# MoE expert loop: the work of narrow (64-row) experts interleaved with wide experts, with a reordered expert list and a re-divided PSUM budget

A Trainium2 kernel in Tile, reviewed for correctness before it was run.

## The reference

~~~python
import math
import jax, jax.numpy as jnp
from jax import lax
import numpy as np
D_MODEL = 1024
BATCH = 1
SEQ = 256
DEPTH = 2
CHUNK = 64
Q_BLOCK = 128
RMS_EPS = 1e-6
CONV_WIDTH = 4
MLA_HEADS = 4
MLA_NOPE = 128
MLA_ROPE = 64
MLA_V = 128
MLA_QK_DIM = MLA_NOPE + MLA_ROPE
MLA_Q_RANK = 512
MLA_KV_RANK = 256
MLA_WIDTH = MLA_HEADS * MLA_V
MLA_SCALE = MLA_QK_DIM ** -0.5
ROPE_THETA = 10000.0
LRU_WIDTH = 512
LRU_BLOCKS = 8
LRU_BLOCK = LRU_WIDTH // LRU_BLOCKS
LRU_C = 8.0
GDN_HEADS = 4
GDN_DK = 128
GDN_DV = 128
GDN_WIDTH = GDN_HEADS * GDN_DV
D_MIX = MLA_WIDTH + LRU_WIDTH + GDN_WIDTH
IN_WIDTHS = (MLA_Q_RANK, MLA_KV_RANK, MLA_ROPE, LRU_WIDTH, LRU_WIDTH, GDN_HEADS * GDN_DK, GDN_HEADS * GDN_DK, GDN_WIDTH, GDN_WIDTH, GDN_HEADS, GDN_HEADS)
D_IN = sum(IN_WIDTHS)
D_FF_DENSE = 2816
N_EXPERTS = 8
TOP_K = 2
D_FF_EXPERT = 3584
N_DENSE = (DEPTH + 1) // 2
N_MOE = DEPTH // 2
kernel_name = "hybrid_mla_rglru_gdn_moe_trunk"
def rmsnorm(x, gain):
    xf = x.astype(jnp.float32)
    y = xf * lax.rsqrt(jnp.mean(xf * xf, axis=-1, keepdims=True) + RMS_EPS)
    return (y * gain.astype(jnp.float32)).astype(x.dtype)
def l2norm(x):
    return x * lax.rsqrt(jnp.sum(x * x, axis=-1, keepdims=True) + RMS_EPS)
def causal_depthwise_conv(x, w):
    c = x.shape[-1]
    return lax.conv_general_dilated(x, w[:, None, :].astype(x.dtype), window_strides=(1,), padding=[(w.shape[0] - 1, 0)], dimension_numbers=('NWC', 'WIO', 'NWC'), feature_group_count=c)
def rope_tables(positions):
    inv_freq = ROPE_THETA ** (-jnp.arange(0, MLA_ROPE, 2, dtype=jnp.float32) / MLA_ROPE)
    ang = positions.astype(jnp.float32)[..., None] * inv_freq
    return jnp.cos(ang), jnp.sin(ang)
def apply_rope(x, cos, sin):
    half = x.shape[-1] // 2
    x1 = x[..., :half].astype(jnp.float32)
    x2 = x[..., half:].astype(jnp.float32)
    c = cos[:, :, None, :]
    s = sin[:, :, None, :]
    return jnp.concatenate([x1 * c - x2 * s, x2 * c + x1 * s], axis=-1).astype(x.dtype)
def chunk_causal_attention(q, k, v):
    b, s, h, dqk = q.shape
    n_blocks = s // Q_BLOCK
    q_blocks = jnp.moveaxis(q.reshape(b, n_blocks, Q_BLOCK, h, dqk), 1, 0)
    key_chunk = jnp.arange(s) // CHUNK
    def one_block(args):
        blk, q_blk = args
        scores = jnp.einsum('bqhd,bkhd->bhqk', q_blk, k, preferred_element_type=jnp.float32) * MLA_SCALE
        q_chunk = (blk * Q_BLOCK + jnp.arange(Q_BLOCK)) // CHUNK
        visible = q_chunk[:, None] >= key_chunk[None, :]
        probs = jax.nn.softmax(jnp.where(visible, scores, -jnp.inf), axis=-1)
        return jnp.einsum('bhqk,bkhd->bqhd', probs.astype(v.dtype), v)
    out = lax.map(one_block, (jnp.arange(n_blocks), q_blocks))
    return jnp.moveaxis(out, 0, 1).reshape(b, s, h, v.shape[-1])
def mla_mixer(c_q, c_kv, k_rope, cos, sin, q_norm, w_uq, kv_norm, w_ukv, q_head_norm, k_head_norm, out_norm):
    b, s, _ = c_q.shape
    q = (rmsnorm(c_q, q_norm) @ w_uq).reshape(b, s, MLA_HEADS, MLA_QK_DIM)
    kv = (rmsnorm(c_kv, kv_norm) @ w_ukv).reshape(b, s, MLA_HEADS, MLA_NOPE + MLA_V)
    k_nope, v = kv[..., :MLA_NOPE], kv[..., MLA_NOPE:]
    k_pe = jnp.broadcast_to(k_rope[:, :, None, :], (b, s, MLA_HEADS, MLA_ROPE))
    k = jnp.concatenate([k_nope, k_pe], axis=-1)
    q = rmsnorm(q, q_head_norm)
    k = rmsnorm(k, k_head_norm)
    q = jnp.concatenate([q[..., :MLA_NOPE], apply_rope(q[..., MLA_NOPE:], cos, sin)], axis=-1)
    k = jnp.concatenate([k[..., :MLA_NOPE], apply_rope(k[..., MLA_NOPE:], cos, sin)], axis=-1)
    o = chunk_causal_attention(q, k, v)
    return rmsnorm(o.reshape(b, s, MLA_WIDTH), out_norm)
def linear_recurrence(a, u):
    def combine(left, right):
        a_l, b_l = left
        a_r, b_r = right
        return a_l * a_r, a_r * b_l + b_r
    _, h = lax.associative_scan(combine, (a, u), axis=1)
    return h
def rglru_mixer(x_in, gate_in, conv_w, conv_b, w_a, b_a, w_x, b_x, lam, out_norm):
    b, s, _ = x_in.shape
    xc = (causal_depthwise_conv(x_in, conv_w) + conv_b).astype(jnp.float32)
    xg = xc.reshape(b, s, LRU_BLOCKS, LRU_BLOCK)
    r = jax.nn.sigmoid(jnp.einsum('bsgi,gij->bsgj', xg, w_a.astype(jnp.float32)).reshape(b, s, LRU_WIDTH) + b_a.astype(jnp.float32))
    i = jax.nn.sigmoid(jnp.einsum('bsgi,gij->bsgj', xg, w_x.astype(jnp.float32)).reshape(b, s, LRU_WIDTH) + b_x.astype(jnp.float32))
    log_a = -LRU_C * r * jax.nn.softplus(-lam.astype(jnp.float32))
    a = jnp.exp(log_a)
    u = jnp.sqrt(-jnp.expm1(2.0 * log_a)) * (i * xc)
    h = linear_recurrence(a, u)
    y = h * jax.nn.gelu(gate_in.astype(jnp.float32))
    return rmsnorm(y, out_norm).astype(x_in.dtype)
def chunk_gated_delta_rule(q, k, v, g, beta):
    b, s, h, dk = q.shape
    dv = v.shape[-1]
    nc = s // CHUNK
    def to_chunks(t):
        return jnp.moveaxis(t.reshape((b, nc, CHUNK) + t.shape[2:]), 3, 1)
    q, k, v, g, beta = map(to_chunks, (q * dk ** -0.5, k, v, g, beta))
    g = jnp.cumsum(g, axis=-1)
    idx = jnp.arange(CHUNK)
    causal = idx[:, None] >= idx[None, :]
    strict = idx[:, None] > idx[None, :]
    gdiff = g[..., :, None] - g[..., None, :]
    decay = jnp.where(causal, jnp.exp(jnp.where(causal, gdiff, 0.0)), 0.0)
    k_beta = k * beta[..., None]
    a_low = jnp.where(strict, jnp.einsum('bhncd,bhnsd->bhncs', k_beta, k) * decay, 0.0)
    rhs = jnp.concatenate([v * beta[..., None], k_beta * jnp.exp(g)[..., None]], axis=-1)
    sol = lax.linalg.triangular_solve(a_low, rhs, left_side=True, lower=True, unit_diagonal=True)
    u, w = sol[..., :dv], sol[..., dv:]
    attn_intra = jnp.einsum('bhncd,bhnsd->bhncs', q, k) * decay
    q_decayed = q * jnp.exp(g)[..., None]
    k_to_end = k * jnp.exp(g[..., -1:] - g)[..., None]
    chunk_decay = jnp.exp(g[..., -1])
    def step(state, inp):
        u_c, w_c, qd_c, att_c, ke_c, dec_c = inp
        v_new = u_c - jnp.einsum('bhcd,bhde->bhce', w_c, state)
        o_c = jnp.einsum('bhcd,bhde->bhce', qd_c, state) + jnp.einsum('bhcs,bhse->bhce', att_c, v_new)
        state = state * dec_c[..., None, None] + jnp.einsum('bhcd,bhce->bhde', ke_c, v_new)
        return state, o_c
    xs = tuple(jnp.moveaxis(t, 2, 0) for t in (u, w, q_decayed, attn_intra, k_to_end, chunk_decay))
    _, o = lax.scan(step, jnp.zeros((b, h, dk, dv), jnp.float32), xs)
    return jnp.transpose(jnp.moveaxis(o, 0, 2), (0, 2, 3, 1, 4)).reshape(b, s, h, dv)
def gdn_mixer(q_in, k_in, v_in, z_in, a_in, b_in, conv_w, a_log, dt_bias, out_norm):
    bsz, s, _ = q_in.shape
    qkv = jax.nn.silu(causal_depthwise_conv(jnp.concatenate([q_in, k_in, v_in], axis=-1), conv_w)).astype(jnp.float32)
    qd = GDN_HEADS * GDN_DK
    q = l2norm(qkv[..., :qd].reshape(bsz, s, GDN_HEADS, GDN_DK))
    k = l2norm(qkv[..., qd:2 * qd].reshape(bsz, s, GDN_HEADS, GDN_DK))
    v = qkv[..., 2 * qd:].reshape(bsz, s, GDN_HEADS, GDN_DV)
    beta = jax.nn.sigmoid(b_in.astype(jnp.float32))
    g = -jnp.exp(a_log.astype(jnp.float32)) * jax.nn.softplus(a_in.astype(jnp.float32) + dt_bias.astype(jnp.float32))
    o = chunk_gated_delta_rule(q, k, v, g, beta)
    z = z_in.astype(jnp.float32).reshape(bsz, s, GDN_HEADS, GDN_DV)
    o = rmsnorm(o, out_norm) * jax.nn.silu(z)
    return o.reshape(bsz, s, GDN_WIDTH).astype(q_in.dtype)
def swiglu(h, w_gate, w_up, w_down):
    return (jax.nn.silu(h @ w_gate) * (h @ w_up)) @ w_down
def moe_swiglu(h, router_w, w_gate, w_up, w_down):
    b, s, d = h.shape
    t = h.reshape(b * s, d)
    logits = (t @ router_w).astype(jnp.float32)
    top_val, top_idx = lax.top_k(logits, TOP_K)
    gates = jax.nn.softmax(top_val, axis=-1)
    combine = jnp.sum(jax.nn.one_hot(top_idx, N_EXPERTS, dtype=jnp.float32) * gates[..., None], axis=1)
    out = jnp.zeros_like(t)
    for e in range(N_EXPERTS):
        out = out + combine[:, e:e + 1].astype(t.dtype) * swiglu(t, w_gate[e], w_up[e], w_down[e])
    return out.reshape(b, s, d)
def setup_inputs(seed: int = 0) -> dict:
    key = jax.random.key(seed)
    ks = list(jax.random.split(key, 48))
    def nk():
        return ks.pop()
    def nrm(shape, scale):
        return scale * jax.random.normal(nk(), shape, jnp.float32)
    def gain(shape):
        return 1.0 + 0.02 * jax.random.normal(nk(), shape, jnp.float32)
    L = DEPTH
    x = jax.random.normal(nk(), (BATCH, SEQ, D_MODEL), jnp.float32)
    steps = jax.random.randint(nk(), (BATCH, SEQ), 1, 3, dtype=jnp.int32)
    offset = jax.random.randint(nk(), (BATCH, 1), 0, 4096, dtype=jnp.int32)
    positions = offset + jnp.cumsum(steps, axis=1, dtype=jnp.int32) - steps[:, :1]
    u_lam = jax.random.uniform(nk(), (L, LRU_WIDTH), jnp.float32, 0.9, 0.999)
    a0 = u_lam ** (1.0 / LRU_C)
    lru_lambda = jnp.log(a0) - jnp.log1p(-a0)
    dt = jnp.exp(jax.random.uniform(nk(), (L, GDN_HEADS), jnp.float32, math.log(1e-3), math.log(1e-1)))
    gdn_dt_bias = dt + jnp.log(-jnp.expm1(-dt))
    gdn_a_log = jnp.log(jax.random.uniform(nk(), (L, GDN_HEADS), jnp.float32, 1.0, 16.0))
    return {
        'x': x,
        'positions': positions,
        'mix_norm': gain((L, D_MODEL)),
        'w_in': nrm((L, D_MODEL, D_IN), D_MODEL ** -0.5),
        'mla_q_norm': gain((L, MLA_Q_RANK)),
        'mla_w_uq': nrm((L, MLA_Q_RANK, MLA_HEADS * MLA_QK_DIM), MLA_Q_RANK ** -0.5),
        'mla_kv_norm': gain((L, MLA_KV_RANK)),
        'mla_w_ukv': nrm((L, MLA_KV_RANK, MLA_HEADS * (MLA_NOPE + MLA_V)), MLA_KV_RANK ** -0.5),
        'mla_q_head_norm': gain((L, MLA_QK_DIM)),
        'mla_k_head_norm': gain((L, MLA_QK_DIM)),
        'mla_out_norm': gain((L, MLA_WIDTH)),
        'lru_conv_w': nrm((L, CONV_WIDTH, LRU_WIDTH), CONV_WIDTH ** -0.5),
        'lru_conv_b': nrm((L, LRU_WIDTH), 0.02),
        'lru_w_a': nrm((L, LRU_BLOCKS, LRU_BLOCK, LRU_BLOCK), LRU_BLOCK ** -0.5),
        'lru_b_a': nrm((L, LRU_WIDTH), 0.02),
        'lru_w_x': nrm((L, LRU_BLOCKS, LRU_BLOCK, LRU_BLOCK), LRU_BLOCK ** -0.5),
        'lru_b_x': nrm((L, LRU_WIDTH), 0.02),
        'lru_lambda': lru_lambda,
        'lru_out_norm': gain((L, LRU_WIDTH)),
        'gdn_conv_w': nrm((L, CONV_WIDTH, 2 * GDN_HEADS * GDN_DK + GDN_WIDTH), CONV_WIDTH ** -0.5),
        'gdn_a_log': gdn_a_log,
        'gdn_dt_bias': gdn_dt_bias,
        'gdn_out_norm': gain((L, GDN_DV)),
        'w_out': nrm((L, D_MIX, D_MODEL), D_MIX ** -0.5),
        'ffn_norm': gain((L, D_MODEL)),
        'dense_w_gate': nrm((N_DENSE, D_MODEL, D_FF_DENSE), D_MODEL ** -0.5),
        'dense_w_up': nrm((N_DENSE, D_MODEL, D_FF_DENSE), D_MODEL ** -0.5),
        'dense_w_down': nrm((N_DENSE, D_FF_DENSE, D_MODEL), D_FF_DENSE ** -0.5),
        'router_w': nrm((N_MOE, D_MODEL, N_EXPERTS), D_MODEL ** -0.5),
        'moe_w_gate': nrm((N_MOE, N_EXPERTS, D_MODEL, D_FF_EXPERT), D_MODEL ** -0.5),
        'moe_w_up': nrm((N_MOE, N_EXPERTS, D_MODEL, D_FF_EXPERT), D_MODEL ** -0.5),
        'moe_w_down': nrm((N_MOE, N_EXPERTS, D_FF_EXPERT, D_MODEL), D_FF_EXPERT ** -0.5),
    }
def reference(x, positions, mix_norm, w_in, mla_q_norm, mla_w_uq, mla_kv_norm, mla_w_ukv, mla_q_head_norm, mla_k_head_norm, mla_out_norm, lru_conv_w, lru_conv_b, lru_w_a, lru_b_a, lru_w_x, lru_b_x, lru_lambda, lru_out_norm, gdn_conv_w, gdn_a_log, gdn_dt_bias, gdn_out_norm, w_out, ffn_norm, dense_w_gate, dense_w_up, dense_w_down, router_w, moe_w_gate, moe_w_up, moe_w_down):
    cos, sin = rope_tables(positions)
    split_at = tuple(int(v) for v in np.cumsum(IN_WIDTHS)[:-1])
    for layer in range(DEPTH):
        h = rmsnorm(x, mix_norm[layer])
        (c_q, c_kv, k_rope, lru_x, lru_gate, g_q, g_k, g_v, g_z, g_a, g_b) = jnp.split(h @ w_in[layer], split_at, axis=-1)
        y_mla = mla_mixer(c_q, c_kv, k_rope, cos, sin, mla_q_norm[layer], mla_w_uq[layer], mla_kv_norm[layer], mla_w_ukv[layer], mla_q_head_norm[layer], mla_k_head_norm[layer], mla_out_norm[layer])
        y_lru = rglru_mixer(lru_x, lru_gate, lru_conv_w[layer], lru_conv_b[layer], lru_w_a[layer], lru_b_a[layer], lru_w_x[layer], lru_b_x[layer], lru_lambda[layer], lru_out_norm[layer])
        y_gdn = gdn_mixer(g_q, g_k, g_v, g_z, g_a, g_b, gdn_conv_w[layer], gdn_a_log[layer], gdn_dt_bias[layer], gdn_out_norm[layer])
        x = x + jnp.concatenate([y_mla, y_lru, y_gdn], axis=-1) @ w_out[layer]
        h = rmsnorm(x, ffn_norm[layer])
        if layer % 2 == 0:
            x = x + swiglu(h, dense_w_gate[layer // 2], dense_w_up[layer // 2], dense_w_down[layer // 2])
        else:
            x = x + moe_swiglu(h, router_w[layer // 2], moe_w_gate[layer // 2], moe_w_up[layer // 2], moe_w_down[layer // 2])
    return x
_drawn_inputs = setup_inputs
def setup_inputs(seed=0):
    import zlib
    import numpy as np
    out = dict(_drawn_inputs(seed))
    spreads = {}
    factors = {'mla_k_head_norm': 3.228, 'lru_b_a': 4.76, 'lru_b_x': 8.0}
    for name, (base, spread) in spreads.items():
        noise = np.random.default_rng([zlib.crc32(name.encode()), seed]).standard_normal(out[name].shape)
        drawn = base * np.exp(spread * noise) if base else spread * noise
        out[name] = __import__('jax').numpy.asarray(drawn.astype(out[name].dtype))
    for name, factor in factors.items():
        out[name] = (out[name] * factor).astype(out[name].dtype)
    return out
~~~

## The kernel before

This version passed the check below.

Parts that the change does not touch are left out, as marked.

~~~python
from contextlib import ExitStack
import numpy as np
import concourse.bass as bass
import concourse.tile as tile
from concourse import mybir
F32 = mybir.dt.float32
F32R = mybir.dt.float32r
BF16 = mybir.dt.bfloat16
I32 = mybir.dt.int32
AF = mybir.ActivationFunctionType
ALU = mybir.AluOpType
AX = mybir.AxisListType
PSUM = bass.MemoryType.PSUM
P = 128
D = 1024
S = 256
NT = S // P
KD = D // P
DEPTH = 2
EPS = 1e-6
NEG = -1.0e30
HEADS = 4
SCALE = 192.0 ** -0.5
DK_SCALE = 128.0 ** -0.5
FF = 2816
KF = FF // P
NE = 8
FE = 3584
NG = FE // 512
KE = FE // P
RAW = 5
RAW2 = 5
AHEAD = 1
FREE = 2
ON_ACT = {
# ... lines 36 to 38 left out
HEAD = ("q", "h", "h")
HLSEQ = "aaabaaa"
RP = 4
PLAN = {
    0: """
        stats! gdn_in stats stats gdn_in! gdn_in gdn_in! gdn_in! gdn_in! gdn_in gdn_in gdn_in gdn_in! gdn_in
        gdn_in gdn_in! gdn_in! gdn_in gdn_in prm misc gdn_in misc gdn_in gdn_in gdn gdn gdn gdn! gdn gdn!
        gdn! gdn gdn gdn setup lru_in gdn! gdn gdn gdn gdn gdn! gdn! gdn! lru_in gdn gdn lru_in lru_in! gdn!
        lru_in! gdn! lru_out lru_in! lru_in lru_out lru_in lru_out lru_out! gdn! lru_in gdn mla_in lru_out
        gdn! mla_in lru_out mla_in lru_out mla_in! mla_in mla_qkv! mla_in mla_qkv! mla_in! attn mla_qkv!
        mla_in mla_in! mla_qkv mla_qkv! mla_qkv! mla_qkv mla_qkv mla_qkv zgate mla_qkv! mla_qkv mla_qkv
        mla_qkv mla_qkv! mla_qkv attn attn attn! mla_qkv mla_qkv! attn! gdn_out! attn! attn attn zgate
        zgate! zgate! zgate wo1! attn! attn! wo1 attn! gdn_out! gdn_out! free wo1! attn! wo1 wo0 wo0 wo0!
        wo0 wo2 wo1 wo2 wo2! wo0 wo2 wo2
    """.split(),
    1: """
        gdn_in! stats stats gdn_in stats! gdn_in gdn_in! gdn_in gdn_in gdn_in! gdn_in! gdn_in gdn_in gdn_in!
        gdn_in gdn_in gdn_in gdn_in gdn_in gdn_in! gdn_in! prm! misc gdn_in lru_in misc gdn gdn gdn! gdn!
        lru_in gdn gdn gdn! gdn! gdn gdn! gdn! gdn lru_in gdn! gdn! gdn! lru_in gdn lru_in! gdn! gdn gdn gdn
        lru_in gdn gdn! lru_in gdn! gdn! gdn! lru_in lru_out lru_out! lru_out lru_in lru_out mla_in! mla_in!
        lru_out lru_out lru_out! mla_in attn! mla_in! mla_in mla_in! mla_qkv mla_in mla_qkv! mla_qkv! mla_in
        mla_in mla_qkv mla_qkv mla_qkv mla_qkv mla_qkv zgate mla_qkv! mla_qkv mla_qkv mla_qkv mla_qkv!
        mla_qkv! mla_qkv mla_qkv attn attn! attn attn! mla_qkv attn! zgate attn attn! zgate attn! attn zgate
        zgate wo1 attn gdn_out! wo1 gdn_out! gdn_out wo1 attn! wo1 wo0 wo0 wo0 wo0 wo2! wo2 wo1 wo2! free
        wo2 wo0 wo2
    """.split(),
}
HL2 = 3
HL = 3
LATE = 4
HP = P // 2
NARROW = 3
ORDER = (None, 0, 3, 4, 1, 5, 6, 2)
YB = 6
PRM = [
    ("mixg", 8), ("ffng", 8), ("qng", 4), ("kvng", 2), ("lcw", 16), ("lcb", 4), ("lba", 4), ("lbx", 4),
    ("log", 4), ("gcw", 48), ("gog", 1), ("qhn", 1), ("khn", 1), ("qhr", 64), ("khr", 64), ("alog", 4),
    ("dtb", 4), ("mog", 512), ("wa", 512), ("wx", 512),
]
CST = [
    ("ident", 128), ("tri", 128), ("suf", 128), ("neg", 128), ("lev", 5 * 32), ("id32", 32), ("iota", 128), ("ifreq", 32),
    ("before", 64), ("lam", 8), ("rw", 64),
]
def _offsets(spec):
    o, r = {}, 0
    for n, w in spec:
        o[n] = (r, w)
        r += w
    return o, r
PRM_OFF, NPRM = _offsets(PRM)
NPRM_A = PRM_OFF["mog"][0]
CST_OFF, NCST = _offsets(CST)
def body(tc, A, out, layers=DEPTH):
    nc = tc.nc
    V, SC, G, SY = nc.vector, nc.scalar, nc.gpsimd, nc.sync
    keep = tc.keep_in_program_order
    pinned = [False]
    class Ordered:
        def _emit(self, f, *a, **k):
            i = f(*a, **k)
            if pinned[0]:
                pinned[0] = False
                keep(i)
            return i
        def matmul(self, *a, **k):
# ... lines 104 to 106 left out
    T = Ordered()
# ... lines 108 to 112 left out
    def mk(pool, shape, dt, tag):
        return pool.tile(shape, dt, tag=tag, name=nm(tag))
    with top:
        cpool = top.enter_context(tc.tile_pool(name="cpool", bufs=1))
        rawp = top.enter_context(tc.tile_pool(name="rawp", bufs=RAW))
        hlp = top.enter_context(tc.tile_pool(name="hlp", bufs=HL))
        yp = top.enter_context(tc.tile_pool(name="yp", bufs=YB))
        small = top.enter_context(tc.tile_pool(name="small", bufs=2))
        xp = top.enter_context(tc.tile_pool(name="xp", bufs=1))
        psum = top.enter_context(ExitStack())
        pgd = psum.enter_context(tc.tile_pool(name="pgd", bufs=3, space=PSUM))
        ptp = psum.enter_context(tc.tile_pool(name="ptp", bufs=2, space=PSUM))
        pmm = psum.enter_context(tc.tile_pool(name="pmm", bufs=3, space=PSUM))
# ... lines 126 to 153 left out
        def rsqrt_into(dst, src, scale, eps):
            n = list(src.shape)
            V.tensor_scalar(dst, src, scale, eps, ALU.mult, ALU.add)
            G.tensor_tensor(out=dst, in0=dst, in1=mhalf[:, 0:1].to_broadcast(n) if len(n) == 2 else
                            mhalf[:, 0:1].unsqueeze(2).to_broadcast(n), op=ALU.pow)
        def softplus_into(dst, x, n):
# ... lines 160 to 178 left out
        def open_raw2():
            raw2 = top.enter_context(tc.tile_pool(name="raw2", bufs=RAW2))
            hl2.append(top.enter_context(tc.tile_pool(name="hl2", bufs=HL2)))
# ... lines 182 to 186 left out
        def ht_tile(tag):
            return gp[-1].tile([P, 512], F32R, tag=tag, name=nm(tag), bufs=2)
        def load(src, n=2048, halves=False):
            kind = head.pop(0) if head else "r"
            if kind != "r":
                if kind == "h":
                    bufs = [mk(hl2[0], [P, 1024], F32R, x) for x in "hl"]
                elif kind == "y":
                    bufs = [mk(yp, [P, 1024], F32R, "y") for _ in range(2)]
                else:
                    bufs = [ht_tile(x) for _ in range(2) for x in ("hth", "htl")]
                w = n // len(bufs)
                bufs = [b.bitcast(F32) for b in bufs]
                for q, b in enumerate(bufs):
                    SY.dma_start(b, src[:, w * q:w * q + w])
                m = len(bufs) // 2
                return [bufs[:m], bufs[m:]]
            pool, tag = raw_pools[rawi[0] % len(raw_pools)]
            rawi[0] += 1
            t = mk(pool, [P, 2048], F32, tag)
            if rawi[0] == 1 or halves:
# ... lines 208 to 210 left out
                SY.dma_start(t[:, n // 2:n], src[:, n // 2:])
            else:
                SY.dma_start(t[:, :n], src)
            return [[t[:, q:min(q + 1024, n)]] for q in range(0, n, 1024)]
        def split(pieces):
            n = sum(w.shape[1] for w in pieces)
            pool = hl_pools[hli[0] % len(hl_pools)]
            hli[0] += 1
            h = mk(pool, [P, 1024], F32R, "h")
            lo = mk(pool, [P, 1024], F32R, "l")
            at = 0
            for w in pieces:
                c = slice(at, at + w.shape[1])
                at += w.shape[1]
                SC.activation(h[:, c], w, AF.Copy)
                V.tensor_tensor(out=lo[:, c], in0=w, in1=h[:, c].bitcast(F32), op=ALU.subtract)
            return h[:, :n], lo[:, :n]
        def chunk(src, nk, cols, halves=False):
            parts = []
            for half in early.pop() if early else load(src, nk * cols, halves):
                h, lo = split(half)
                kn = h.shape[1] // cols
# ... lines 233 to 240 left out
        def proj_steps(parts, xh, xl, pool, tag):
            ps = mk(pool, [P, 2, S], F32, tag)
            n = len(parts)
            for k, (h, lo) in enumerate(parts):
                if k == n // 2:
# ... lines 246 to 265 left out
        def setup():
# ... lines 267 to 272 left out
            ang = small.tile([P, NT, 32], F32, tag="ang", name="ang", bufs=1)
# ... lines 274 to 280 left out
            k = small.tile([P, NT, 32], F32, tag="rk", name="rk", bufs=1)
# ... lines 282 to 286 left out
            cosa = small.tile([P, NT, 32], F32, tag="cosa", name="cosa", bufs=1)
# ... lines 288 to 310 left out
        def token_stats(sqv, nk, scale, rtok, rbc, ps_pool, ps_tag, to_sbuf=True):
            red = small.tile([P, S], F32, tag="red", name=nm("red"), bufs=1)
# ... lines 313 to 322 left out
            for t in range(NT):
                T.matmul(psb[:, t * P:(t + 1) * P], lhsT=rtok[:, t:t + 1].to_broadcast([P, P]), rhs=ident,
                         start=True, stop=True)
            if not to_sbuf:
                return psb[:, :S]
            SC.activation(rbc, psb[:, :S], AF.Copy)
# ... lines 329 to 331 left out
        def mixer(l):
            with ExitStack() as st:
                st_m = st.enter_context(ExitStack())
                mp = st_m.enter_context(tc.tile_pool(name=f"mix{l}", bufs=1))
                def b2k(shape=None, tag="g2k", dt=F32, bufs=8):
                    return mp.tile(shape or [P, 4, P], dt, tag=tag, name=nm(tag), bufs=bufs)
                def yhl(tag):
                    return mk(yp, [P, 1024], F32R, "y").rearrange("p (k t) -> p k t", k=4)
                def m4k(tag="m4k", dt=F32, shape=None, bufs=9):
                    return mp.tile(shape or [P, 4, S], dt, tag=tag, name=nm(tag), bufs=bufs)
                def on_act(site):
                    return site in ON_ACT[l]
                def copy(site, dst, src, scale=None):
                    if on_act(site):
                        SC.activation(dst, src, AF.Copy, scale=1.0 if scale is None else scale)
                    elif scale is None:
                        V.tensor_copy(dst, src)
                    else:
                        V.tensor_scalar_mul(dst, src, scale)
                def by_head(site, dst, src, factor):
                    if on_act(site):
                        for h in range(HEADS):
                            SC.activation(dst[:, h], src[:, h], AF.Copy, scale=factor[:, h:h + 1])
                    else:
                        V.tensor_tensor(out=dst, in0=src, in1=bc(factor, list(dst.shape), 2), op=ALU.mult)
                def head_squares(site, dst, sq, src):
                    if on_act(site):
                        for h in range(HEADS):
                            SC.activation(sq[:, h], src[:, h], AF.Square, accum_out=dst[:, h:h + 1])
                    else:
                        SC.activation(sq, src, AF.Square)
                        V.tensor_reduce(out=dst, in_=sq, axis=AX.X, op=ALU.add)
# ... lines 364 to 378 left out
                def conv4(cb, co, wname, blk0, bias=None):
                    w = R(l, wname)
                    for b in range(2):
                        c0 = (blk0 + b) * 4
                        SC.activation(co[:, b], cb[:, b, 0:S], AF.Identity, scale=w[:, c0:c0 + 1],
                                      bias=0.0 if bias is None else bias[:, blk0 + b:blk0 + b + 1])
                        for j in range(1, 4):
                            V.scalar_tensor_tensor(co[:, b], cb[:, b, j:j + S], w[:, c0 + j:c0 + j + 1],
# ... lines 387 to 431 left out
                def gdn_in():
# ... lines 433 to 437 left out
                    for i in range(6):
                        ps = yield from w_in(i)
                        cb = mp.tile([P, 2, S + 3], F32, tag="cb", name=nm("cb"), bufs=2)
# ... lines 441 to 444 left out
                        if i < 4:
# ... lines 446 to 451 left out
                            sums(i, sq)
                        else:
                            t = b2k([P, 2, S], "v2k", bufs=2)
                            SC.activation(t, co, AF.Silu)
# ... lines 456 to 458 left out
                def gdn():
# ... lines 460 to 501 left out
                    AA = [aad[:, 0], aad[:, 1], aao]
# ... lines 503 to 514 left out
                    NS = NT * HEADS
# ... lines 516 to 518 left out
                    def nbm(m):
                        t = mp.tile([P, NS, 32], F32, tag="nbm", name=nm("nbm"), bufs=2)
# ... lines 521 to 527 left out
                    def small_t(tag, dt=F32):
                        return mp.tile([P, NS, 32], dt, tag=tag, name=nm(tag), bufs=1)
# ... lines 530 to 722 left out
                def mla_qkv():
# ... lines 724 to 783 left out
                    for t in range(NT):
# ... lines 785 to 795 left out
                        s2 = small.tile([P, 64], F32, tag="s2k", name=nm("s2k"), bufs=1)
# ... lines 797 to 902 left out
                def advance(name, whole):
# ... lines 904 to 908 left out
                    if name in ("prm", "setup"):
                        if name not in gens and (name != "setup" or l == 0):
                            gens[name] = None
                            stages[name]()
                        return
                    if name not in gens:
                        gens[name] = stages[name]()
                    g = gens[name]
                    while g is not None:
                        try:
                            next(g)
                        except StopIteration:
                            g = gens[name] = None
                        if not whole:
                            break
                for name in PLAN[l]:
                    pinned[0] = name.endswith("!")
                    advance(name.rstrip("*!"), name.endswith("*"))
                pinned[0] = False
                assert all(g is None for g in gens.values()), [n for n, g in gens.items() if g is not None]
        def dense(l):
            with ExitStack() as st:
                fp = st.enter_context(tc.tile_pool(name=f"ffn{l}", bufs=1))
# ... lines 932 to 937 left out
                def gate(f, ps):
                    g1 = fp.tile([P, S], F32, tag="g1", name=nm("g1"), bufs=2)
                    V.tensor_tensor(out=g1, in0=ps[:, 0], in1=rbc, op=ALU.mult)
                    sg = fp.tile([P, S], F32, tag="sg", name=nm("sg"), bufs=2)
                    SC.activation(sg, g1, AF.Silu)
                    G.tensor_tensor(out=sg, in0=sg, in1=rbc, op=ALU.mult)
                    hd = fp.tile([P, S], F32, tag="hd", name=nm("hd"), bufs=2)
                    V.tensor_tensor(out=hd, in0=ps[:, 1], in1=sg, op=ALU.mult)
                    SC.activation(hh[:, f], hd, AF.Copy)
                    V.tensor_tensor(out=hl[:, f], in0=hd, in1=hh[:, f].bitcast(F32), op=ALU.subtract)
                waiting = []
                for f in range(KF):
                    waiting.append((f, proj(chunk(A["dgu"][f], KD, 256), xh, xl, *wide[f % 2])))
                    if f == 0:
                        stats = norm_stats(rbc, rtok, ptp, "tp")
                    if f < 3:
                        pinned[0] = f > 0
                        next(stats, None)
                    if f > 1:
                        while waiting:
                            gate(*waiting.pop(0))
                if l + 1 < layers:
                    load_prm(l + 1)
                for dp in range(4):
                    pd = [mk(pool, [P, S], F32, tag) for pool, tag in wide]
                    for k0 in range(0, KF, 8):
                        kn = min(8, KF - k0)
                        parts = chunk(A["ddn"][dp][:, k0 * 256:(k0 + kn) * 256], kn, 256)
                        for b in range(2):
                            for k in range(kn):
                                h, lo = parts[k]
                                mm3(pd[b], (h[:, b * P:(b + 1) * P], lo[:, b * P:(b + 1) * P]),
                                    (hh[:, k0 + k], hl[:, k0 + k]), k0 + k == 0, k0 + k == KF - 1)
                    for b in range(2):
                        d = 2 * dp + b
                        V.tensor_tensor(out=xT[:, d], in0=pd[b], in1=xT[:, d], op=ALU.add)
        def moe(l):
            psum.close()
            with ExitStack() as st:
                ep = st.enter_context(tc.tile_pool(name="moe", bufs=1))
                ptp = st.enter_context(tc.tile_pool(name="ptpe", bufs=2, space=PSUM))
                pgu = st.enter_context(tc.tile_pool(name="pgu", bufs=4, space=PSUM))
                pyp = st.enter_context(tc.tile_pool(name="pye", bufs=1, space=PSUM))
                rtok = mk(ep, [P, NT], F32, "ertok")
                acc = mk(ep, [P, NT, D], F32, "acc")
                xth, xtl = (x.rearrange("p k t -> p (k t)").rearrange("p (t d) -> p t d", t=NT) for x in x_split())
                posm = mk(ep, [P, NT, NE], F32, "posm")
                comb = mk(ep, [P, NT, NE], F32, "comb")
                cnt = mk(ep, [P, 1], I32, "cnt")
                gain = mk(ep, [P, KD], F32, "gain")
                V.tensor_copy(gain, R(l, "ffng"))
                rwg = mk(ep, [P, KD, NE], F32, "rwg")
                V.tensor_tensor(out=rwg, in0=C("rw").rearrange("p (k e) -> p k e", k=KD), in1=bc(gain, [P, KD, NE], 2),
                                op=ALU.mult)
                idr = mk(ep, [P, P], F32R, "idr")
                V.tensor_copy(idr, ident)
                tri_b = mk(ep, [P, P], BF16, "tri_b")
                ones_b = mk(ep, [P, P], BF16, "ones_b")
                V.tensor_copy(tri_b, C("tri"))
                V.tensor_copy(ones_b, ones)
                gather_last, hold = [], []
                def gather(group, first=None):
                    n = len(group)
                    per = 4 // n
                    oh = mk(ep, [P, NT, n, P], F32R, "oh")
                    ohT = ep.tile([P, n, S], F32R, tag="ohT", name=nm("ohT"), bufs=2)
                    rs = ep.tile([P, n], F32, tag="rs", name=nm("rs"), bufs=2)
                    for t in range(NT):
                        for j, (slot, narrow) in enumerate(group):
                            if narrow:
                                oh_last = V.tensor_scalar(
                                    oh[:, t, j].rearrange("p (a c) -> p a c", a=2),
                                    C("iota")[:, :HP].unsqueeze(1).to_broadcast([P, 2, HP]), slot(t), None, ALU.is_equal)
                            else:
                                oh_last = V.tensor_scalar(oh[:, t, j], C("iota"), slot(t), None, ALU.is_equal)
                    xe = []
                    for _, narrow in group:
                        dts = [F32] if narrow else [F32R, F32R]
                        xe.append([mk(yp, [P, 1024], dt, "y").rearrange("p (k c) -> p k c", k=KD) for dt in dts])
                    if first:
# ... lines 1018 to 1030 left out
                    for kp in range(KD // per):
                        pg = mk(*((pyp, [P, per, n, P], F32, f"py{kp}") if first else (ptp, [P, per, n, P], F32, "tp")))
                        for k in range(per):
                            kk = per * kp + k
# ... lines 1035 to 1064 left out
                lj = lg.unsqueeze(2).to_broadcast(sh)
                li = lg.unsqueeze(3).to_broadcast(sh)
                gt = mk(ep, sh, F32, "gt")
                eq = mk(ep, sh, F32, "eq")
                rank = mk(ep, [P, NT, NE], F32, "rank")
                sel = mk(ep, [P, NT, NE], BF16, "sel")
                V.tensor_tensor(out=eq, in0=lj, in1=li, op=ALU.is_equal)
                V.tensor_tensor(out=gt, in0=lj, in1=li, op=ALU.is_gt)
                V.tensor_tensor(out=eq, in0=eq, in1=C("before").rearrange("p (i j) -> p i j", i=NE)
                                .unsqueeze(1).to_broadcast(sh), op=ALU.mult)
# ... lines 1075 to 1080 left out
                T.matmul(ppos[:, 1], lhsT=tri_b, rhs=sel[:, 1], start=False, stop=True)
                def by_rows(hf, t):
                    pg = mk(pgu, [P, 512], F32, "gu")
                    for k in range(4):
                        T.transpose(pg[:, k * P:(k + 1) * P], xT[:, 4 * hf + k, t * P:(t + 1) * P], ident)
                    cs = slice(512 * hf, 512 * hf + 512)
                    SC.activation(xth[:, t, cs], pg, AF.Copy)
                    V.tensor_tensor(out=xtl[:, t, cs], in0=pg, in1=xth[:, t, cs].bitcast(F32), op=ALU.subtract)
# ... lines 1089 to 1092 left out
                def more_rows():
                    with tc.issue_after(lg_last.ins):
                        for hf, t in ((0, 1), (1, 0), (1, 1)):
                            by_rows(hf, t)
                def late():
                    ssq = mk(ep, [P, NT, 2], F32, "ssq")
                    junk = mk(ep, [P, 512], F32, "junk")
                    for t in range(NT):
                        for hf in range(2):
                            SC.activation(junk, acc[:, t, 512 * hf:512 * hf + 512], AF.Square,
                                          accum_out=ssq[:, t, hf:hf + 1])
                    V.tensor_tensor(out=rtok, in0=ssq[:, :, 0], in1=ssq[:, :, 1], op=ALU.add)
                    rsqrt_into(rtok, rtok, 1.0 / D, EPS)
# ... lines 1106 to 1128 left out
                NO = NE - 1
# ... lines 1130 to 1168 left out
                def place(i):
                    if not i:
                        return lambda t: posm[:, t, 0:1], lambda t: comb[:, t, 0:1], None
                    o = ORDER[i]
                    return lambda t: poss[:, t, o:o + 1], lambda t: combs[:, t, o:o + 1], o
                first0, rest0 = gather([(place(0)[0], False)], more_rows)
# ... lines 1175 to 1181 left out
                def experts(again):
                    with ExitStack() as s3:
                        raw_pools[:] = [(p, t) for _, p, t in ring2]
                        head[:] = () if again else HEAD
                        hl_pools[:] = [hlp if x == "a" else hl2[0] for x in HLSEQ * (not again)] + [hlp, hl2[0]] * 1000
                        hli[0] = 0
                        gp.append(s3.enter_context(tc.tile_pool(name=f"exp{int(again)}", bufs=1)))
                        def is_narrow(i):
                            return not again and i > 0 and ORDER[i] < NARROW
                        slots = [place(i)[0] for i in range(NE)]
                        if again:
                            left = mk(gp[-1], [P, NE, NT], F32, "left")
                            for i in range(NE):
                                skip = HP if i and ORDER[i] < NARROW else P
                                for t in range(NT):
                                    V.tensor_scalar_add(left[:, i, t:t + 1], slots[i](t), -float(skip))
                            slots = [lambda t, i=i: left[:, i, t:t + 1] for i in range(NE)]
                        def gate_up(i, mid):
                            xe, _, rs = routed[i]
                            sg = gp[-1].tile([P, 512], F32, tag="esg", name=nm("esg"), bufs=2)
                            if is_narrow(i):
                                ps = mk(pgu, [P, 512], F32, "gu")
                                for m in range(2):
                                    for hf in range(2):
                                        parts = take()
                                        for k in range(4):
                                            kk = 4 * hf + k
                                            for b in range(2):
                                                T.matmul(ps[HP * b:HP * b + HP, 256 * m:256 * m + 256],
# ... lines 1211 to 1219 left out
                            for m in range(2):
                                ps.append(mk(pgu, [P, 512], F32, "gu"))
                                for hf in range(2):
                                    parts = take()
                                    for k in range(4):
                                        kk = 4 * hf + k
                                        mm3(ps[m], (xe[0][:, kk], xe[1][:, kk]), parts[k], kk == 0, kk == KD - 1)
                                if m == 0:
# ... lines 1228 to 1231 left out
                        def turn(i, sg):
                            n = 2 if is_narrow(i) else 4
                            pt = mk(ptp, [P, n, P], F32, "tp")
                            for k in range(n):
                                T.transpose(pt[:, k], sg[:, k * P:(k + 1) * P], ident)
                            if is_narrow(i):
                                ht = gp[-1].tile([P, n, P], F32, tag="hth", name=nm("htn"), bufs=2)
                                keep(SC.activation(ht, pt, AF.Copy))
                                return ht,
                            hth, htl = (ht_tile(x).rearrange("p (k c) -> p k c", k=4) for x in ("hth", "htl"))
                            keep(SC.activation(hth, pt, AF.Copy))
                            keep(V.tensor_tensor(out=htl, in0=pt, in1=hth.bitcast(F32), op=ALU.subtract))
                            return hth, htl
                        def down(i, gi, ht, py, mid=None):
                            for c in range(2):
                                if c and mid:
                                    mid()
                                parts = take()
                                for k in range(2):
                                    f = 2 * c + k
                                    first, last = gi == 0 and f == 0, gi == NG - 1 and f == 3
                                    for hf in range(2):
                                        cs = slice(512 * hf, 512 * hf + 512)
                                        if is_narrow(i):
                                            T.matmul(py[0][HP * hf:HP * hf + HP],
                                                     lhsT=ht[0][:, f % 2, HP * (f // 2):HP * (f // 2) + HP],
                                                     rhs=parts[k][:, cs], start=first, stop=last)
                                        else:
                                            h, lo = parts[k]
                                            mm3(py[hf], (ht[0][:, f], ht[1][:, f]), (h[:, cs], lo[:, cs]), first, last)
                        def combine(i, py):
                            ohT = routed[i][1]
                            narrow = is_narrow(i)
                            gates = place(i)[1]
                            yh = mk(hl2[0], [P, 1024], F32R, "h")
                            yl = mk(hl2[0], [P, 1024], F32R, "l")
                            for hf in range(2):
                                cs = slice(512 * hf, 512 * hf + 512)
                                rows = slice(HP * hf, HP * hf + HP) if narrow else slice(0, P)
                                ys = slice(0, 512) if narrow else cs
                                if not (narrow and hf):
                                    SC.activation(yh[:, ys], py[hf], AF.Copy)
                                    V.tensor_tensor(out=yl[:, ys], in0=py[hf], in1=yh[:, ys].bitcast(F32),
                                                    op=ALU.subtract)
                                for t in range(NT):
                                    pc = mk(ptp, [P, 512], F32, "tp")
                                    for q, yy in enumerate((yh, yl)):
                                        T.matmul(pc, lhsT=ohT[rows, t * P:(t + 1) * P], rhs=yy[rows, ys],
                                                 start=q == 0, stop=q == 1)
                                    V.scalar_tensor_tensor(acc[:, t, cs], pc, gates(t), acc[:, t, cs],
                                                           ALU.mult, ALU.add)
                                    if i == NE - 1:
                                        SY.dma_start(out[t * P:(t + 1) * P, cs], acc[:, t, cs])
                        def fetch(group):
                            got, rest = gather([(slots[i], is_narrow(i)) for i in group])
                            rest()
                            return got
                        routed = fetch([0]) if again else list(first0)
                        work = [(i, gi) for i in range(NE) for gi in range(NG)]
                        specs = []
                        def weights(name, i, *at):
                            if not i:
                                return A[name][(0, *at)]
                            return A[name][(bass.ds(number[ORDER[i]], 1), *at)].rearrange("o p c -> (o p) c")
                        for w, before in zip(work + [None], [None] + work):
                            if w:
                                specs += [("mgu", w[0], (w[1], m, hf), 4, 512) for m in range(2) for hf in range(2)]
                            if before:
                                specs += [("mdn", before[0], (2 * before[1] + c,), 2, 1024) for c in range(2)]
                        ready, taken = [], [0]
                        def fresh(name, i, at, nk, cols):
                            halves = not specs
                            if is_narrow(i):
                                got = []
                                for half in load(weights(name, i, *at), nk * cols, halves):
                                    for t in half:
                                        got += [t[:, c:c + cols] for c in range(0, t.shape[1], cols)]
                                return got
                            return chunk(weights(name, i, *at), nk, cols, halves)
                        def take():
                            while specs and len(ready) <= AHEAD:
                                with ExitStack() as held:
                                    if not again and taken[0] == LATE:
                                        finish()
                                    if not again and FREE <= taken[0] < 3:
                                        for ins in hold:
                                            held.enter_context(tc.issue_after(ins.ins))
                                    ready.append(fresh(*specs.pop(0)))
                                taken[0] += 1
                            return ready.pop(0)
                        last, py, ht = None, None, []
                        for i, gi in work + [(None, None)]:
                            cur, ht = ht, []
                            def mid():
                                if last is not None:
                                    cur.extend(turn(last[0], last[2]))
                            if i is not None:
                                if gi == 1 and i % 2 == 0 and i + 1 < NE:
                                    routed += fetch([x for x in (i + 1, i + 2) if x < NE])
                                sg = gate_up(i, mid)
                            if last is not None:
                                li, lgi = last[:2]
                                if lgi == 0:
                                    py = [mk(pyp, [P, 512], F32, f"py{hf}") for hf in range(1 if is_narrow(li) else 2)]
                                down(li, lgi, cur, py, (lambda: ht.extend(turn(i, sg))) if (i, gi) == work[-1] else None)
                                if lgi == NG - 1:
                                    combine(li, py)
                            last = (i, gi, sg)
                number = []
                experts(False)
                rv = nc.values_load(cnt[0:1, 0:1], min_val=0, max_val=S)
                with tc.If(rv > 0):
                    experts(True)
        for l in range(layers):
            mixer(l)
            if l % 2 == 0:
                dense(l)
            else:
                moe(l)
def layout(inp):
    f = {k: np.asarray(v) for k, v in inp.items()}
    c = np.ascontiguousarray
    L = DEPTH
    a = {}
    a["xT"] = c(f["x"][0].T.reshape(KD, P, S).transpose(1, 0, 2))
    a["pos"] = c(f["positions"][0].reshape(NT, P).T)
    def cols(v, n):
        return v.reshape(n, P).T
    def row(v):
        return np.broadcast_to(v.reshape(1, -1), (P, v.size))
    prm = np.zeros((L, P, NPRM), np.float32)
    for l in range(L):
        def put(name, val):
            o, w = PRM_OFF[name]
            prm[l, :, o:o + w] = val
        put("mixg", cols(f["mix_norm"][l], 8))
# ... lines 1368 to 1432 left out
    a["ddn"] = c(f["dense_w_down"][0].reshape(KF, P, 4, 256).transpose(2, 1, 0, 3)).reshape(4, P, KF * 256)
    gu = np.stack([f["moe_w_gate"][0], f["moe_w_up"][0]], 0).reshape(2, NE, 2, 4, P, NG, 512)
    a["mgu"] = c(gu.transpose(1, 5, 0, 2, 4, 3, 6)).reshape(NE, NG, 2, 2, P, 2048)
    a["mdn"] = c(f["moe_w_down"][0].reshape(NE, KE // 2, 2, P, D).transpose(0, 1, 3, 2, 4)).reshape(
        NE, KE // 2, P, 2048)
    return a
def kernel(**inputs):
# ... lines 1440 to 1444 left out
    for n, v in arrays.items():
        aps[n] = nc.dram_tensor(n, v.shape, mybir.dt.from_np(v.dtype), kind="ExternalInput").ap()
    out = nc.dram_tensor("out", (S, D), F32, kind="ExternalOutput").ap()
# ... lines 1448 to 1452 left out
~~~

## The change

The expert loop used to finish one expert before it began the next. This version spreads the 21 work items of the three narrow experts evenly among the 35 items of the wide ones, after a lead of a few wide items, so that cheap narrow matmuls alternate with items that also need weight splitting. A narrow expert accumulates its down projection in its own PSUM tile `py2` while a wide expert holds `py0` and `py1`; the bank comes from `pgu`, which drops from four buffers to three. `ORDER` is rearranged so that narrow experts sit at positions 1, 3 and 5, and the output store moves to whichever expert ends the list.

~~~diff
--- before.py
+++ after.py
@@ -67,9 +67,10 @@
 HL = 3
 LATE = 4
 HP = P // 2
 NARROW = 3
-ORDER = (None, 0, 3, 4, 1, 5, 6, 2)
+LEAD = 2
+ORDER = (None, 0, 3, 1, 4, 2, 5, 6)
 YB = 6
 PRM = [
     ("mixg", 8), ("ffng", 8), ("qng", 4), ("kvng", 2), ("lcw", 16), ("lcb", 4), ("lba", 4), ("lbx", 4),
     ("log", 4), ("gcw", 48), ("gog", 1), ("qhn", 1), ("khn", 1), ("qhr", 64), ("khr", 64), ("alog", 4),
@@ -975,9 +976,9 @@
             psum.close()
             with ExitStack() as st:
                 ep = st.enter_context(tc.tile_pool(name="moe", bufs=1))
                 ptp = st.enter_context(tc.tile_pool(name="ptpe", bufs=2, space=PSUM))
-                pgu = st.enter_context(tc.tile_pool(name="pgu", bufs=4, space=PSUM))
+                pgu = st.enter_context(tc.tile_pool(name="pgu", bufs=3, space=PSUM))
                 pyp = st.enter_context(tc.tile_pool(name="pye", bufs=1, space=PSUM))
                 rtok = mk(ep, [P, NT], F32, "ertok")
                 acc = mk(ep, [P, NT, D], F32, "acc")
                 xth, xtl = (x.rearrange("p k t -> p (k t)").rearrange("p (t d) -> p t d", t=NT) for x in x_split())
@@ -1279,16 +1280,20 @@
                                         T.matmul(pc, lhsT=ohT[rows, t * P:(t + 1) * P], rhs=yy[rows, ys],
                                                  start=q == 0, stop=q == 1)
                                     V.scalar_tensor_tensor(acc[:, t, cs], pc, gates(t), acc[:, t, cs],
                                                            ALU.mult, ALU.add)
-                                    if i == NE - 1:
+                                    if i == work[-1][0]:
                                         SY.dma_start(out[t * P:(t + 1) * P, cs], acc[:, t, cs])
                         def fetch(group):
                             got, rest = gather([(slots[i], is_narrow(i)) for i in group])
                             rest()
                             return got
                         routed = fetch([0]) if again else list(first0)
-                        work = [(i, gi) for i in range(NE) for gi in range(NG)]
+                        work = [(i, gi) for i in range(NE) for gi in range(NG) if not is_narrow(i)]
+                        thin = [(i, gi) for i in range(NE) for gi in range(NG) if is_narrow(i)]
+                        at = [LEAD + (j + 1) * (len(work) - LEAD) // len(thin) for j in range(len(thin))]
+                        for j in reversed(range(len(thin))):
+                            work.insert(at[j], thin[j])
                         specs = []
                         def weights(name, i, *at):
                             if not i:
                                 return A[name][(0, *at)]
@@ -1318,9 +1323,9 @@
                                             held.enter_context(tc.issue_after(ins.ins))
                                     ready.append(fresh(*specs.pop(0)))
                                 taken[0] += 1
                             return ready.pop(0)
-                        last, py, ht = None, None, []
+                        last, pys, ht = None, {}, []
                         for i, gi in work + [(None, None)]:
                             cur, ht = ht, []
                             def mid():
                                 if last is not None:
@@ -1331,9 +1336,11 @@
                                 sg = gate_up(i, mid)
                             if last is not None:
                                 li, lgi = last[:2]
                                 if lgi == 0:
-                                    py = [mk(pyp, [P, 512], F32, f"py{hf}") for hf in range(1 if is_narrow(li) else 2)]
+                                    pys[li] = [mk(pyp, [P, 512], F32, x)
+                                               for x in (("py2",) if is_narrow(li) else ("py0", "py1"))]
+                                py = pys[li]
                                 down(li, lgi, cur, py, (lambda: ht.extend(turn(i, sg))) if (i, gi) == work[-1] else None)
                                 if lgi == NG - 1:
                                     combine(li, py)
                             last = (i, gi, sg)
~~~

## The check

The check is the build for the chip, then a run in the instruction-level simulator with its race detector on. The run must end, and the outputs must be finite and agree with the reference within bounds. The ways it can end:

A. it passes
B. a data race: two accesses to the same memory (SBUF, PSUM or DRAM) that nothing orders, a PSUM bank conflict among them
C. a semaphore race: a wait that different increments can meet, or an increment or clear that is not ordered with a wait and can change what the wait sees
D. deadlock or hang: instructions wait on each other for ever, whether the build finds the cycle, the simulator stops, or the run times out
E. NaN or inf turns up in an output or on the way
F. wrong values: finite, but they differ from the reference by more than the check allows
G. a read of memory that was never written or still holds another tile's data, or an access out of bounds
H. the build refuses the kernel: no space, an operand or instruction that the hardware rules do not allow, or a check of the builder such as low-precision accumulation
I. the chip stops the program with an error

## The review, before the run

**Work list.** Narrow positions are 1, 3 and 5, so `work` starts with 35 wide items (experts 0, 2, 4, 6, 7) and `thin` has 21. `at[j] = 2 + (j+1)*33//21` gives:
- expert 1: 3, 5, 6, 8, 9, 11, 13
- expert 3: 14, 16, 17, 19, 20, 22, 24
- expert 5: 25, 27, 28, 30, 31, 33, 35

Wide index 8 is (2,1), 15 is (4,1) and 22 is (6,1). These are the items at which `fetch` runs for [3,4], [5,6] and [7]. Each expert is in `routed` before its first item. In the `again` pass `thin` is empty, so the division is never evaluated and the order is as before.

**PSUM.** 2 (`tp`) + 3 (`gu`) + `py0`, `py1`, `py2` = 8 banks, which is all there are. The first gather has n=1 and per=4, so it uses only `py0` and `py1`. The wide and narrow accumulation groups are in different banks. Each `py2` is combined before the next narrow expert's first `down`: `combine(1)` runs in the trip of wide 13, `down(3,0)` in that of wide 14. A wide `gate_up` needs two `gu` tiles, so three suffice there.

**Weights.** `specs` is built from the same `work`, four `mgu` then two `mdn` per trip, matching the takes. `finish()` still runs during (0,0).

**Output.** `work[-1]` is (5,6). `combine(7)` runs one trip earlier, so expert 5 is the last to add to `acc`. Its combine covers both halves and both token tiles.

**Gathered inputs, tag `y`, 6 slots.**
- At wide 8: 1 (expert 1) + 2 (expert 2) + 3 new = 6.
- At wide 15: 1 + 2 + 3 = 6.
- At wide 22: 1 (expert 3) + 1 (expert 5) + 2 (expert 6) + 2 new = 6.

It fits with nothing spare.

**`ohT` and `rs`, `bufs=2`, one tile per group.** A group's `ohT` lives until the last `combine` of its members; its `rs` lives until their last `gate_up`.
- Fetch [3,4] at wide 8: group [0] was combined in the trip of wide 7. Two groups are live, which is safe.
- Fetch [5,6] at wide 15: `combine(1)` ran in the trip of wide 13 and `combine(2)` in the trip of (3,0). Safe.
- Fetch [7] at wide 22: (3,6) is inserted before wide 24, since 14*33//21 = 22 and 2+22 = 24. `combine(3)` therefore runs in the trip of wide 24. Group [3,4] is still live, [5,6] is live, and [7] asks for a third tile of each tag.

The old sequential order never had three groups live.

**Can the scheduler work around it?** The new `ohT` write waits for `combine(3)`, and the new `rs` write waits for `gate_up(3,6)`. Both come later in the code and both need intermediate `turn` calls.

The code of `rest()` is hidden, but GpSimd and DMA cannot read PSUM, so evacuating a transpose into `ohT` is ACT or DVE work from a PSUM tile. If the `ohT` transpose and the `rs` product each take a `tp` tile, both `tp` slots are stuck. `turn` for (3,5), inside `gate_up(6,1)`, then gets none. `esg` with two buffers fills, and (3,6) is never reached.

Even with one `tp` slot free, `keep(SC.activation(hth, pt, AF.Copy))` and `keep(V.tensor_tensor(out=htl...` ask for program order on ACT and DVE. They follow the blocked writes and precede `combine(3)`, so if `keep` orders them behind those writes, that also closes a cycle. Escape requires the blocked copies to hold at most one `tp` slot and `keep` not to order against them.

**Numerics.** Only the order of additions into `acc` changes. Group shape [narrow, wide] existed before, and a single wide group exists in the second pass.

**Least trust:** `ohT` and `rs` with two buffers at the fetch of expert 7.

Chances: A 0.14, B 0.02, C 0.01, D 0.73, E 0.01, F 0.03, G 0.02, H 0.03, I 0.01

Forecast: D

## The result

The version deadlocked.

~~~text
DeadlockException: Deadlock detected!
Tile ohT_2099_12093 (needed by I-12152, InstActivation from kernel.py::1050) is waiting for a slot of tag 'ohT' of pool 'moe' (bufs=2); all of that tag's slots are held by ohT_1458_9267, ohT_1766_10622.
Tile tp_2119_12203 (needed by I-12204, InstMatmult from kernel.py::99) is waiting for a slot of tag 'tp' of pool 'ptpe' (bufs=2); all of that tag's slots are held by tp_2105_12149, tp_2106_12153.
Tile rs_2100_12094 (needed by I-12156, InstTensorCopy from kernel.py::1056) is waiting for a slot of tag 'rs' of pool 'moe' (bufs=2); all of that tag's slots are held by rs_1459_9268, rs_1767_10623.
Tile esg_2134_12267 (needed by I-12367, InstActivation from kernel.py::1230) is waiting for a slot of tag 'esg' of pool 'exp0' (bufs=2); all of that tag's slots are held by esg_2073_11985, esg_2107_12157.
Tile h_2180_12468 (needed by I-12470, InstActivation from kernel.py::226) is waiting for a slot of tag 'h' of pool 'hl2' (bufs=3); all of that tag's slots are held by h_2156_12347, h_2161_12371, h_2175_12448.
Tile h_2182_12472 (needed by I-12474, InstActivation from kernel.py::226) is waiting for a slot of tag 'h' of pool 'hlp' (bufs=3); all of that tag's slots are held by h_2158_12351, h_2163_12375, h_2177_12452.
Tile raw2_2220_12634 (needed by I-12635, InstDMACopy from kernel.py::214) is waiting for a slot of tag 'raw2' of pool 'raw2' (bufs=5); all of that tag's slots are held by raw2_2128_12247, raw2_2179_12466, raw2_2191_12512, raw2_2204_12562, raw2_2210_12600.
If the tiles on a line above must be live at the same time, raise bufs= for their tag or give some of them another tag.
  line 1455, in kernel: with tile.TileContext(nc) as tc:
~~~

## The repair

A later version passed the same check. Against the failing version:

~~~diff
--- before.py
+++ after.py
@@ -1325,19 +1325,19 @@
                                 taken[0] += 1
                             return ready.pop(0)
                         last, pys, ht = None, {}, []
                         for i, gi in work + [(None, None)]:
                             cur, ht = ht, []
                             def mid():
                                 if last is not None:
                                     cur.extend(turn(last[0], last[2]))
                             if i is not None:
-                                if gi == 1 and i % 2 == 0 and i + 1 < NE:
+                                if i % 2 == 0 and gi == (5 if i + 2 == NE else 1):
                                     routed += fetch([x for x in (i + 1, i + 2) if x < NE])
                                 sg = gate_up(i, mid)
                             if last is not None:
                                 li, lgi = last[:2]
                                 if lgi == 0:
                                     pys[li] = [mk(pyp, [P, 512], F32, x)
                                                for x in (("py2",) if is_narrow(li) else ("py0", "py1"))]
                                 py = pys[li]
                                 down(li, lgi, cur, py, (lambda: ht.extend(turn(i, sg))) if (i, gi) == work[-1] else None)
~~~

## Why

**The lines.** `gather` gives each fetched group one `ohT` and one `rs`, both with `bufs=2`. A group's `ohT` is read until the last `combine` of its members. The fetch ran on `if gi == 1 and i % 2 == 0 and i + 1 < NE:`, which follows only the even experts, and those are all wide. In the old sequential order, at the fetch in the trip of (i, 1), every member of the groups before [i-1, i] had been combined, the last in the trip of (i-1, 0), so at most two groups were live, the new one counted. The new `ORDER` makes the odd members 1, 3 and 5 narrow, and `work.insert(at[j], thin[j])` spreads them out, so a narrow member can outlast its wide partner.

**The arithmetic.** Number the wide items 0 to 34.
- Expert 4 is wide 14 to 20 and expert 6 is wide 21 to 27.
- Expert 3's last two items go in before wide 22 and wide 24 (`at[12]` = 22, `at[13]` = 24).
- The order is therefore (6,0), (3,5), (6,1), (6,2), (3,6), (6,3).
- The fetch of [7] is in the trip of (6,1), while `combine(3)` is in the trip of (6,3).

At that fetch [3,4] and [5,6] hold both slots of each tag. The three earlier fetches each leave at most two groups live, the new one counted.

**The message.** The numbers fit a one-expert group. After `ohT_2099` and `rs_2100` come two `y` tiles and `KD // per` = 2 `tp` tiles, then the held `tp_2105` and `tp_2106`, then `esg_2107`. A two-expert group takes three `y` and four `tp` before that and would overrun. Lines 1050 and 1056 lie in the omitted part of `gather`.

In code order:
1. The fetch of [7] fills `tp_2105` and `tp_2106`. The activation that writes `ohT_2099` waits for `combine(3)`. The copy that writes `rs_2100` waits for the last use of [3,4]'s `rs`, at the latest in `gate_up(3,6)`. Neither `tp` slot is given back.
2. The `mid()` call of (6,1) turns (3,5). Its tile is `tp_2119`, the one `tp` tile allocated between `esg_2107` and `esg_2134`, and it gets no slot.
3. `esg_2073`, the gate output of (3,5), is thus never read by its `turn`. `esg_2107`, that of (6,1), still has to be read by a later `turn`. `esg_2134`, for (6,2), gets no slot.
4. `gate_up(3,6)` and `combine(3)`, which would free the oldest `rs` and `ohT`, come after all this.

The `h` and `raw2` lines look like weight tiles backing up behind the stopped work.

**The repair.** Its one changed condition, `gi == (5 if i + 2 == NE else 1)`, moves only the fetch of [7], from (6,1) to (6,5), which is wide 26. By then `gate_up(3,6)` and `combine(3)`, the latter at wide 24, stand earlier in the code. Only [5,6] is still live, so [7] takes the second slot. Expert 7 starts at wide 28, so the fetch is still in time. This cures the cycle by keeping live groups at two. Dropping `i + 1 < NE` changes nothing, since the largest even `i` is 6.

The cut of `pgu` to three buffers, `py2`, `pys` and the moved output store are not in the cycle; no `gu` or `py` tile is named, and the repair leaves them alone.

**Not settled.** Whether `bufs=3` on `ohT` and `rs` would also do, and whether SBUF has room for it, was not run. What order `keep` imposes is not visible and is not needed for this cycle.

## On a chip

The builder raised the exception at `with tile.TileContext(nc) as tc:`, so the build gave no program to run and a chip could not show the fault. This rests on the tool message; nothing shown says what a program with these slots and this order would do on hardware.

## The review in hindsight

The review was right in letter, tags and place. The deciding step was to give each `ohT` an end of life, "until the last `combine` of its members", and check every fetch against the new list. Only at wide 22 did the count reach three, with `combine(3)` two wide items later.

The second step mattered as much: asking whether the scheduler could work around the late slot. The answer, "both `tp` slots are stuck", with (3,5)'s `turn` and the two `esg` buffers behind them, matches the first four lines of the tool's list.

Two details rested on code that is not printed. The review supposed that an "`rs` product" takes a `tp` tile; the message names the `InstTensorCopy` that writes `rs` and shows both `tp` slots held, which fits, but the lines themselves are hidden, as the review said. The fallback, that `keep` "also closes a cycle" even with one `tp` slot free, rests on an ordering rule that the printed code does not define, and the run never needed it.

## What to carry to other kernels

When work that ran in sequence is interleaved, recount for every per-group tile how many groups lie between first write and last read at each allocation; a `bufs` that fitted the old order proves nothing. A tile shared by members that now finish at different times lives as long as the slowest. If an allocation falls due before an older holder's last reader in code order, see what the blocked writer itself holds: here two PSUM slots that the older holder's remaining work needed. Moving the allocation past that last reader cured it with no extra buffers.
